# A change to a kernel

A Trainium2 kernel in raw Bass. Each change is traced through the code before it is run; then its result is given, and at the end why.

## The inputs

From the reference program:

~~~python
D_MODEL = 1024
BATCH = 1
SEQ = 512
DEPTH = 2
HEAD_DIM = 64
ATTN_HEADS = 8
ATTN_KV_HEADS = 2
ATTN_GROUP = ATTN_HEADS // ATTN_KV_HEADS
WINDOW = 128
ATTN_BLOCK = 128
ROPE_THETA = 10000.0
RET_HEADS = 4
RET_DK = 64
RET_DV = 64
RET_CHUNK = 128
GLA_HEADS = 4
GLA_DK = 32
GLA_DV = 64
GLA_CHUNK = 64
GLA_GATE_RANK = 16
GLA_GATE_NORMALIZER = 16.0
EPS = 1e-6
ATTN_W = ATTN_HEADS * HEAD_DIM
RET_W = RET_HEADS * RET_DV
GLA_W = GLA_HEADS * GLA_DV
D_MIX = ATTN_W + RET_W + GLA_W
IN_SIZES = (
    ATTN_HEADS * HEAD_DIM, ATTN_KV_HEADS * HEAD_DIM, ATTN_KV_HEADS * HEAD_DIM, ATTN_W,
    RET_HEADS * RET_DK, RET_HEADS * RET_DK, RET_HEADS * RET_DV, RET_W,
    GLA_HEADS * GLA_DK, GLA_HEADS * GLA_DK, GLA_HEADS * GLA_DV, GLA_W,
    GLA_GATE_RANK,
)
D_IN = sum(IN_SIZES)
IN_SPLITS = [int(s) for s in np.cumsum(IN_SIZES)[:-1]]
Q_BLOCK = 128
LN_EPS = 1e-5
RMS_EPS = 1e-5
N_BUCKETS = 32
MAX_DISTANCE = 2048
N_BIAS_COLS = 16
A_HEADS = 4
A_QK = 64
A_V = 128
D_V = 64
def setup_inputs(seed=0):
    out = dict(first_inputs(seed))
    for name, value in second_inputs(seed + 1).items():
        if name != "x":
            out[name + "_2"] = value
    return out
def setup_inputs(seed=0):
    import zlib
    import numpy as np
    out = dict(_drawn_inputs(seed))
    spreads = {}
    factors = {'pre_norm_gain': 3.238,
     'post_norm_gain': 5.763,
     'attn_sinks': 8.0,
     'gla_gate_b': 8.0,
     'gla_norm_gain': 7.901,
     'ev_lambda_2': 3.077,
     'ev_subln_2': 8.0,
     'od_cmp_pe_2': 7.821,
     'od_q_norm_2': 8.0,
     'od_kv_norm_2': 8.0,
     'ffn_conv_b_2': 8.0}
    for name, (base, spread) in spreads.items():
        noise = np.random.default_rng([zlib.crc32(name.encode()), seed]).standard_normal(out[name].shape)
        drawn = base * np.exp(spread * noise) if base else spread * noise
        out[name] = jnp.asarray(drawn.astype(out[name].dtype))
    for name, factor in factors.items():
        out[name] = (out[name] * factor).astype(out[name].dtype)
    return out
~~~

## The kernel

This version passes the check below. Parts that the changes do not touch are left out, as marked.

~~~python
from contextlib import ExitStack
import numpy as np
import concourse.bass as bass
from concourse import mybir
F32 = mybir.dt.float32
F32R = mybir.dt.float32r
I32 = mybir.dt.int32
ACT = mybir.ActivationFunctionType
ALU = mybir.AluOpType
AX = mybir.AxisListType
P = 128
T = 512
B = 128
# ... lines 14 to 24 left out
SLOTS = 4
# ... lines 26 to 40 left out
def constants():
# ... lines 42 to 74 left out
    for a, b, ok in VECS:
# ... lines 76 to 78 left out
        hot.append(h)
    out["onehot"] = np.concatenate(hot, 1)
    return {k: np.ascontiguousarray(v, dtype=f) for k, v in out.items()}
class Side:
    def __init__(self):
        self.given, self.taken, self.last = {}, {}, None
        self.job = self.seg = self.turn = self.group = self.sq = self.step = 0
# ... lines 86 to 91 left out
    def after(self, sem, n=1):
# ... lines 93 to 101 left out
def build(nc, io, cst, out, stop=None):
    ctx = ExitStack()
    with ctx:
# ... lines 105 to 112 left out
        Z = sb("Z", [NTILES, T])
        BIAS = sb("BIAS", [8 * HSPAN])
        RING = sb("RING", [2 * SLOTS, 8, P])
        S = sb("S", [2, WIDEST])
# ... lines 117 to 127 left out
        for halves, at in ((WHI, 0), (WLO, 2 * TILE)):
            halves.append(nc.alloc_sbuf_tensor_at(f"WTHIRD{at}", [P, 8, P], F32R, offset=ends["BIAS"] + at))
        MROPE = sb("MROPE", [2, T])
        MATS = sb("MATS", [8, P])
        SMALL = sb("SMALL", [1000])
# ... lines 133 to 149 left out
        PS = ctx.enter_context(nc.psum_tensor("PS", [P, 8, T], F32))
        SCR = nc.dram_tensor("bias_vectors", [16, VEC_LEN], F32, kind="Internal").ap()
        IDN, STACK, ROT32, ONES_D, ONES_64, ONES_128, ONES_384, ONES_256 = (MATS[:, i, :] for i in range(8))
        EPS6, EPS5, ONE = TINY[:, 0:1], TINY[:, 1:2], TINY[:, 2:3]
        FREQ, LATE = TINY[:, 4:6], TINY[:, 6:7]
        UNIT_MAX = [TINY[:, c:c + 8] for c in (56, 152, 104)]
        UNIT_DEN = [TINY[:, c:c + 8] for c in (64, 72, 80)]
        UNIT_RDEN = [TINY[:, c:c + 8] for c in (128, 136)]
# ... lines 158 to 188 left out
        KCB = Z[:, 30, 0:124]
        VC = SMALL[0:31, 576:704].rearrange("p (g d) -> p g d", g=2)
# ... lines 191 to 228 left out
        SE = [spare(f"SE{i}", ends["S"] + 4 * UNIT_AT[i], [UNIT_AT[i + 1] - UNIT_AT[i]]) for i in range(4)]
# ... lines 230 to 232 left out
        SE += [RS_WIDE if at is None else spare(f"SEODD{i}", at, [SE_WIDTH[UNIT_BLOCKS[i % 4]]]) for i, at in enumerate(SE_AT)]
# ... lines 234 to 251 left out
        at_scores, at_scaled, at_exp, at_probs, at_turned, at_turn_free, at_values, at_mixed = (
            sem(f"at_{n}") for n in ("scores", "scaled", "exp", "probs", "turned", "turn_free", "values", "mixed"))
# ... lines 254 to 258 left out
        swa_scores, swa_scaled, swa_exp, swa_recip, swa_probs, swa_turned, swa_turn_free, swa_values, swa_mixed = (
            sem(f"swa_{n}") for n in ("scores", "scaled", "exp", "recip", "probs", "turned", "turn_free", "values", "mixed"))
        ret_scores, ret_masked, ret_values, ret_mixed = (sem(f"ret_{n}") for n in ("scores", "masked", "values", "mixed"))
        gla_far, gla_far_free, gla_own, gla_near, gla_weighed, gla_values, gla_mixed, gla_sums = (
            sem(f"gla_{n}") for n in ("far", "far_free", "own", "near", "weighed", "values", "mixed", "sums"))
# ... lines 264 to 269 left out
        def at(part, d0):
# ... lines 271 to 276 left out
        def woven(jobs):
            got, due = [], []
            for j in jobs:
                got.append(j)
                got += due
                due = [j.pop("then")(j)] if "then" in j else []
            got += due
            banks = [j for j in got if j["kind"] != "N"]
# ... lines 285 to 289 left out
            return got
# ... lines 291 to 294 left out
        def turned_halves(jobs, cos, sin):
            return [dict(j, how="halves", then=lambda of: dict(kind="N", chunks=[], of=of, cos=cos, sin=sin, by="dve", how="turn"))
# ... lines 297 to 313 left out
        MOD_W = [spare(f"MODW{k}", at, [2048])[:, :] for k, at in enumerate(
# ... lines 315 to 327 left out
        def first_jobs(l):
# ... lines 329 to 336 left out
            jobs += [quarters(w, 3072, 16, z(GAT), [x[:, k, :].bitcast(F32) for x in (HI, LO) for k in range(KD)],
                              how="gates", l=l)]
# ... lines 339 to 346 left out
        QA, KA, VA, BQ, BK, BV = 0, 4, 8, 12, 18, 24
# ... lines 348 to 357 left out
        CQT, SK, WK, SV, WV, CQ, CKV, KR, QN, QR, KN, MV, CK, CV = 0, 4, 6, 8, 9, 10, 13, 15, 16, 20, 22, 26, 30, 32
        def odd_jobs():
# ... lines 360 to 366 left out
            gates = quarters(w, 1280, 32, z(QN), raw, how="copy")
            gates_turned = dict(kind="V", chunks=[], of=gates, by="act", how="sigmoid", to=GATES)
# ... lines 369 to 377 left out
            got = [ck, cv, cqt[0], cqt[1], windows, cqt[2], cq[0], cmp[0], cq[1], cmp[1], cq[2], cmp[2], ckv[0], cmp[3],
                   ckv[1], cmp[4], sk, cmp[5], sums[0], sums[1], wk, keys, cqt[3], stacked, normed, sv, turned, gates, wv,
                   sv_turned, gates_turned, wv_turned]
            return woven(got)
        def cmp_jobs():
            got = []
            for kv in range(2):
                w1 = io["od_cmp_w1_2"][0, kv]
                for h in range(2):
                    got.append(dict(kind="C", by="act", how="gelu", kv=kv, h=h,
                                    chunks=[[cols(w1, 128 * h, P, 0, 8)], [cols(w1, 128 * h, P, 8, 8)]]))
                part = cols(io["od_cmp_w2_2"][0, kv], 0, 64, 0, 2)
                got.append(dict(kind="C2", by="act", how="kct" if kv == 0 else "vc", kv=kv, back=1,
                                chunks=[[part, at(part, 64)] if kv == 0 else [part]]))
            return got
        def mla_jobs():
# ... lines 394 to 397 left out
            jobs = with_rope([job("F", [[at(cols(wq, (4 * t + i) * 96 + 64, 32, 0, 3), 32 * i) for i in range(4)]],
                                  src, z(QR + t)) for t in range(2)], ROT32, MROPE[:, 0, :], MROPE[:, 1, :]) + jobs
            jobs += [feat(wk, 128 * t, ksrc, z(KN + t), nk=2) for t in range(4)]
            jobs += [job("F", [[at(cols(wq, (2 * t + i) * 96, 64, 0, 3), 64 * i) for i in range(2)]], src, z(QN + t))
                     for t in range(4)]
            return woven(jobs)
        def up_jobs(l):
            w = io["ffn_w_up_2"][l]
            jobs = []
            for j in range(NF):
                jobs.append(feat(w, DFF + 128 * j, src, None, how="conv", j=j))
                jobs.append(feat(w, 128 * j, src, None, how="gate", by="dve", j=j))
# ... lines 410 to 417 left out
        def unit(groups, turns, values, dst, scale, joint=False, diff=False, gates=None, late=False):
            c, side, at = 0, any(g["side"] for g in groups), 0
            for g in groups:
                g["c"], c = c, c + g["n"]
            n_main = sum(not g["side"] for g in groups)
            softmaxes = []
            if joint:
                softmaxes = [(a, 0, c, a) for a in range(2)]
            else:
                for g in groups:
                    for a in range(2):
                        softmaxes.append((a, g["c"], g["n"], a if g["side"] else 2 * side + n_main * a + at))
                    at += not g["side"]
            return dict(groups=groups, turns=turns, values=values, dst=dst, scale=scale, joint=joint, diff=diff, gates=gates,
                        late=late, width=c, side=side, n_main=n_main, softmaxes=softmaxes)
        def group(q, k, n, bias, side=False):
            return dict(q=q, k=k, n=n, bias=bias, side=side)
        def fours(blocks):
            return [blocks[i:i + 4] for i in range(0, len(blocks), 4)]
# ... lines 437 to 440 left out
        def swa_pairs():
            got = []
            for t in range(4):
                for b in range(NB):
                    k0 = max(0, b - 1)
                    n = (b + 1 - k0) * B
                    got.append(dict(t=t, b=b, n=n, q=[half(AQ + t, h, b * B, B) for h in range(2)],
                                    k=[half(AK + (t // 2 + h) % 2, h, k0 * B, n) for h in range(2)], bias=WINDOW[:, 2 * B - n:2 * B],
                                    values=[ztok(AV, kb, 64 * (t // 2), 64) for kb in range(k0, b + 1)]))
            return got
# ... lines 451 to 454 left out
        def even_units():
            got = []
            for h0 in (0, 2):
                for b in UNIT_BLOCKS:
                    n = (b + 1) * B
                    bias = back(BFULL4[:, h0:h0 + 2, :], b * B + 127, n)
                    groups = [group([[half(QA + 2 * m + h0 // 2, h, b * B, B)] for h in range(2)],
                                    [[half(KA + 2 * m + h0 // 2, h, 0, n)] for h in range(2)], n, bias) for m in range(2)]
                    turns = fours([(a, kb * B, B) for kb in range(b + 1) for a in range(2)])
                    values = [(a, ztok(VA + h0 + a, kb, 0, P)) for kb in range(b + 1) for a in range(2)]
                    got.append(unit(groups, turns, values, H[:, h0:h0 + 2, b * B:b * B + B], 64 ** -0.5, diff=True))
            for t in range(2):
                for b in UNIT_BLOCKS:
                    groups, turns, values, c = [], [], [], 0
                    for br, view in ((0, BWIN), (1, BD4), (2, BD16)):
                        k0 = max(0, b - 1) if br == 0 else 0
                        n = (b + 1 - k0) * B
                        groups.append(group([[half(BQ + 2 * br + t, h, b * B, B)] for h in range(2)],
                                            [[half(BK + 2 * br + t, h, k0 * B, n)] for h in range(2)],
                                            n, back(view[:, 2 * t:2 * t + 2, :], (b - k0) * B + 127, n), side=br == 0))
                        for kb in range(k0, b + 1):
                            for a in range(2):
                                turns.append((a, c + (kb - k0) * B, B))
                                values.append((a, ztok(BV + 2 * br + t, kb, 64 * a, 64)))
                        c += n
                    got.append(unit(groups, fours(turns), values, H[:, 4 + t, b * B:b * B + B], 64 ** -0.5, joint=True))
            return got
        def odd_units():
            got = []
            for t in range(4):
                g = t // 2
                for b in UNIT_BLOCKS:
                    n = (b + 1) * B
                    q = [[half(CQT + t, h, b * B, B)] for h in range(2)]
                    rows = [slice(64 * a, 64 * a + 64) for a in range(2)]
                    groups = [group(Z[:, CQT + t, b * B:b * B + B], KCB[:, 62 * g:62 * g + 62], 31,
                                    back(BFULL8[:, 2 * t:2 * t + 2, :], B * b + 480, 31, 16), side=True)]
                    bias = back(BFULL8[:, 2 * t:2 * t + 2, :], B * b + 511, n)
                    groups += [group(q, [[Z[r, kt + (g + a) % 2, 0:n]] for a, r in enumerate(rows)], n, bias) for kt in (SK, WK)]
                    values = [(a, VC[:, g, :]) for a in range(2)]
                    turns = []
                    for br, vt in ((0, SV), (1, WV)):
                        for kb in range(b + 1):
                            for a in range(2):
                                turns.append((a, 31 + br * n + kb * B, B))
                                values.append((a, ztok(vt, kb, 64 * g, 64)))
                    gates = [GATES[:, b * 24 + br * 8 + 2 * t:b * 24 + br * 8 + 2 * t + 2] for br in range(3)]
                    got.append(unit(groups, [[(a, 0, 31) for a in range(2)]] + fours(turns), values,
                                    H[:, t, b * B:b * B + B], 64 ** -0.5, gates=gates, late=b == 0))
            for t in range(4):
                for b in UNIT_BLOCKS:
                    n = (b + 1) * B
                    r0 = [32 * ((2 * t + a) % 4) for a in range(2)]
                    q = [[half(QN + t, a, b * B, B), Z[r0[a]:r0[a] + 32, QR + t // 2, b * B:b * B + B]] for a in range(2)]
                    k = [[half(KN + t, a, 0, n), Z[r0[a]:r0[a] + 32, KR, 0:n]] for a in range(2)]
                    bias = back(CAUSAL, b * B + 127, n).unsqueeze(1).broadcast_to([P, 2, n])
                    turns = fours([(a, kb * B, B) for kb in range(b + 1) for a in range(2)])
                    values = [(a, ztok(MV + t, kb, 64 * a, 64)) for kb in range(b + 1) for a in range(2)]
                    got.append(unit([group(q, k, n, bias)], turns, values, H[:, 4 + t, b * B:b * B + B], 96 ** -0.5))
            return got
        LOWS_AT = {True: {17: (0, 1, 2, 3, 4)},
                   False: {22: (0,), 23: (1,), 24: (2,), 25: (3,), 28: (4,), 32: (5,), 33: (6,)}}
        HIGHS_AT = {True: {18: (0, 1), 19: (2, 3, 4)},
# ... lines 518 to 523 stand in the diff
            n_unit = n_score = n_scaled = n_exp = n_prob = n_value = 0
            mains, sides, filled = [], [], {}
            for u in UNITS["even_mix"] + UNITS["odd_mix"]:
                u["n"], n_unit = n_unit, n_unit + 1
                u["se"] = u["n"] % 4 if u["n"] < len(UNITS["even_mix"]) else 4 + u["n"] % 8
                u["before"] = filled.get(u["se"])
                filled[u["se"]] = u
                for g in u["groups"]:
                    seen = sides if g["side"] else mains
                    g["free"] = (seen[-1] if seen else 0) if g["side"] else (seen[-2] if len(seen) > 1 else 0)
                    g["bank"] = 4 if g["side"] else 2 * (len(mains) % 2)
                    n_score, n_scaled = n_score + 2, n_scaled + 2
                    g["ready"], g["count"] = n_score, n_scaled
                    seen.append(n_scaled)
                n_exp += len(u["softmaxes"])
                n_prob += len(u["softmaxes"]) if not u["diff"] else 4
                n_value += 2
                u["exps"], u["probs"], u["done"] = n_exp, n_prob, n_value
                u["maxima"] = [n_scaled - 1 + a for a in range(2)] if u["joint"] else \
                    [g["count"] - 1 + a for g in u["groups"] for a in range(2)]
# ... lines 544 to 550 stand in the diff
            places = {4 * pair + i for i in range(4)}
            return max(n for n, u in enumerate(units) if any((u["place"] + i) % 10 in places for i in range(len(u["turns"]))))
        stages = [("mod", 0)]
        for l in range(LAYERS):
            stages += [(s, l) for s in ("prenorm", "proj", "mix", "out")][0 if l else 1:]
        stages += [("even_in", 0), ("even_mix", 0), ("even_out", 0), ("up", 0), ("down", 0),
                   ("odd_in", 0), ("odd_up", 0), ("odd_mix", 0), ("odd_out", 0), ("up", 1), ("down", 1)]
        if stop:
            stages = stages[:stages.index(stop) + 1]
        else:
            stages += [("store", 0)]
        def jobs_of(s, l):
            plans = {"mix": lambda: mod_steps(l), "proj": lambda: first_jobs(l),
                     "out": lambda: out_jobs(io["w_out"][l], 8, "copy"), "even_in": even_jobs,
                     "even_out": lambda: out_jobs(io["ev_w_out_2"][0], 6, "res"),
                     "odd_in": odd_jobs, "odd_up": mla_jobs,
                     "odd_out": lambda: out_jobs(io["od_w_out_2"][0], 8, "res"),
                     "up": lambda: up_jobs(l), "down": lambda: down_jobs(l)}
            return plans[s]() if s in plans else []
        N_HI = sum(len(inputs_of(s)) for s, _ in stages if s != "store")
        LINEAR = ("proj", "out", "even_in", "even_out", "up", "down", "odd_in", "odd_up", "odd_out")
        BANKS = {"mod": len(VECTORS) + KD + len(HOT_CUTS), "mix": 4}
        IDLE = {"mod": 5, "prenorm": 4, "out": 6, "even_out": 7, "down": 7, "odd_out": 7, "odd_in": 3}
        HEADS_OF = {("up", 0): 0, ("odd_in", 0): 1, ("up", 1): 2, ("store", 0): 3}
        TAILS = ("out", "even_out", "down", "odd_out")
        HOLDS = ("proj", "even_in", "odd_up")
# ... lines 577 to 579 left out
        def squares_before(s, l):
            n = {"mod": KD, "mix": 4, "even_mix": 4, "odd_in": 5}
            return sum(KD if t in TAILS or (t, m) == ("prenorm", 1) else n.get(t, 0)
                       for t, m in stages[:stages.index((s, l))])
        def used_before(s, l):
            return sum(KD - 2 for t, _ in stages[:stages.index((s, l))] if t in TAILS + ("mod",))
# ... lines 586 to 589 left out
        def group_count(l, g):
            return sum(len(x) for x in GROUPS[:l]) + g + 1
        def steps_through(l, g):
            return KD + 3 + sum(len(mod_steps(x)) for x in range(l)) + sum(sum(x) for x in GROUP_STEPS[l][:g + 1])
        def split_chunks():
            c, landed, n_jobs, n_used, got = 0, [0] * SLOTS, 0, 0, []
            turn, freed = 0, [None, None, None]
            for s, l in stages:
                n_jobs += BANKS.get(s, 0)
                first = len(got)
                for j in jobs_of(s, l):
                    for i, parts in enumerate(j["chunks"]):
                        landed[c % SLOTS] += 16 * len(parts)
                        if j["kind"] == "F":
# ... lines 604 to 606 left out
                            third = (s, l) in THREE and len(got) == first + 1
                            pair, turn = (2, turn) if third else (turn, 1 - turn)
                            got.append((RING[:, c % SLOTS, 0:parts[0][2], :], (loaded[c % SLOTS], landed[c % SLOTS]), c,
# ... lines 610 to 613 left out
            return got
# ... lines 615 to 617 left out
        ROWS_IN = 16 * sum(len(g) for g in VECTORS[1:])
        block = ctx.enter_context(nc.Block())
        @block.gpsimd
        def _(pool):
# ... lines 622 to 629 left out
            with nc.allow_non_contiguous_dma(reason="small operands, a feature to a partition"):
# ... lines 631 to 645 left out
        def _(sp):
# ... lines 647 to 657 left out
            for s, l in stages:
                js = jobs_of(s, l)
                n_jobs += BANKS.get(s, 0)
                for n, j in enumerate(js):
                    for parts in j["chunks"]:
# ... lines 663 to 667 left out
                        if j["kind"] == "M":
                            n_mod += 1
                            sp.dma_start(RING[:, c % SLOTS].rearrange("p k n -> p (k n)"), parts[0][3]).then_inc(loaded[c % SLOTS], 16)
                            freed.append((mod_used, n_mod))
# ... lines 672 to 674 left out
                        if j["kind"] == "F":
                            n_split += 1
                            freed.append((w_split, n_split))
                        else:
                            freed.append((acc_ready, n_jobs + 1))
# ... lines 680 to 687 left out
        def _(pe):
# ... lines 689 to 694 left out
            def begin(by):
# ... lines 696 to 698 left out
                freed.append((frees[by], me.emptied[by]))
# ... lines 700 to 714 left out
            def first_jobs_of(jobs, n, lag, at_step, also):
                banks, at = [begin(j["by"]) for j in jobs], at_split[0]
# ... lines 717 to 720 left out
                for step in range(n + lag * (len(jobs) - 1)):
# ... lines 722 to 725 left out
                    for a, j in enumerate(jobs):
# ... lines 727 to 729 left out
                        if k == 0:
                            pe.wait_ge(w_split, at + a + 1)
                        ins = products(banks[a], pairs[at + a], k, k, k == n - 1, j["src"])
# ... lines 733 to 749 left out
            def linear(jobs, n_inputs, meet=None, lag=LAG, at_step=None, also=None, head=2):
# ... lines 751 to 754 left out
                for j in jobs:
# ... lines 756 to 773 left out
                    elif j["kind"] == "V":
                        tile, m = j["of"]["dst"], j["of"].get("m", P)
                        for b in range(NB):
                            ins = nc.tensor.transpose(bank[:, b * m:b * m + m], tile[:, b * B:b * B + B], IDN[0:m, 0:m])
                    elif j["kind"] == "F":
                        k, total = 0, sum(parts[0][2] for parts in j["chunks"])
# ... lines 780 to 826 left out
                for i in range(n):
                    bank = begin("act")
                    pe.wait_ge(sq_ready, squares + i + 1)
                    done(mm(bank, ones, of[:, i, :], start=True, stop=True))
            def attention(units):
                def scores(u, g):
                    if g["free"]:
                        pe.wait_ge(at_scaled, g["free"])
                    if u["gates"] and g["side"]:
                        mm(PS[:, g["bank"], 0:2 * g["n"]], g["q"], g["k"], start=True, stop=True).then_inc(at_scores, 2)
                        return
                    last = len(g["q"][0]) - 1
                    for k in range(last + 1):
                        for a in range(2):
                            out = PS[:, g["bank"], a * g["n"]:(a + 1) * g["n"]] if g["side"] else PS[:, g["bank"] + a, 0:g["n"]]
                            if g["side"] and a:
                                pe.wait_ge(at_scores, g["ready"] - 1)
                            ins = mm(out, g["q"][a][k], g["k"][a][k], start=(k == 0), stop=(k == last))
                            if k == last:
                                ins.then_inc(at_scores, 1)
                def turn(u, i):
                    if i == 0:
                        pe.wait_ge(at_probs, u["probs"])
                    at = u["turn"] + i
                    if turns_collected(at):
                        pe.wait_ge(at_turn_free, turns_collected(at))
# ... lines 853 to 859 stand in the diff
                    if u["n"]:
                        pe.wait_ge(at_mixed, u["n"])
                    blocks = [(ET_SLOTS[(u["place"] + i) % 10][0:w, x, :]) for i, four in enumerate(u["turns"])
                              for x, (a, c, w) in enumerate(four)]
                    last = len(blocks) - 2
                    for a in range(2) if u["diff"] else [None]:
                        for i, ((b, v), probs) in enumerate(zip(u["values"], blocks)):
                            if a is not None and b != a:
                                continue
                            out = PS[:, 7, b * B:b * B + B] if u["diff"] else PS[64 * b:64 * b + 64, 7, 0:B]
                            ins = mm(out, v, probs, start=(i < 2), stop=(i >= last))
                            if i >= last:
                                ins.then_inc(at_values, 1)
                def head_sums():
                    pe.wait_ge(at_scaled, units[-1]["groups"][-1]["count"])
                    for k in range(4):
                        pe.wait_ge(sq_ready, n_sq + k + 1)
                        ins = mm(PS[32 * k:32 * k + 32, 0, :], ONES_128[:, 0:32], SQ4[:, k, :], start=True, stop=True)
                    ins.then_inc(sub_sums, 1)
                def head_rstd():
                    pe.wait_ge(sub_rstd, 1)
                    for k in range(4):
                        r = slice(32 * k, 32 * k + 32)
                        ins = mm(PS[:, k, :], ONES_128[r, :], RSUB[r, :], start=True, stop=True)
                    ins.then_inc(sub_spread, 1)
                even = units is UNITS["even_mix"]
                n = len(units)
                for i in range(-1, n + 4):
                    turns = range(len(units[i - 3]["turns"])) if 0 <= i - 3 < n else []
                    groups = units[i + 1]["groups"] if i + 1 < n else []
                    for x in range(max(len(turns), len(groups))):
                        if x < len(turns):
                            turn(units[i - 3], x)
                        if x < len(groups):
                            scores(units[i + 1], groups[x])
                    if 0 <= i - 4 < n:
                        values(units[i - 4])
# ... lines 897 to 900 left out
            def swa_lane(l):
# ... lines 902 to 908 left out
                def turn(i):
# ... lines 910 to 913 left out
                    for a in range(2):
                        for c in range(nb):
                            ins = nc.tensor.transpose(PS[:, 4, (a * nb + c) * B:(a * nb + c + 1) * B],
                                                      pair_e(i % 3, a, 2 * B)[:, c * B:c * B + B], IDN)
                    ins.then_inc(swa_turned, 1)
                def values(i):
# ... lines 920 to 924 left out
                    for c in range(nb):
                        for a in range(2):
                            ins = mm(PS[64 * a:64 * a + 64, 5, 0:B], u["values"][c], PAIR_ET[:, i % 3, a, c, :],
# ... lines 928 to 932 left out
                for i in range(MIX_SLOTS):
                    if i + 1 < len(todo):
                        scores(i + 1)
                    if 0 <= i - 1 < len(todo):
                        turn(i - 1)
                    if i >= 2:
                        values(i - 2)
                    yield
            def state_lane(l):
# ... lines 942 to 995 left out
                def far(qb):
                    for jb in range(qb):
# ... lines 998 to 1001 left out
                        used.append((gla_far_free, 6 * l + (0, 0, 1, 3)[qb] + jb + 1))
                def own(qb):
# ... lines 1004 to 1010 left out
                    used.append((gla_weighed, NB * l + qb + 1))
# ... lines 1012 to 1018 left out
                def near_turned(qb):
                    pe.wait_ge(gla_kept, NB * l + qb + 1)
                    for t in range(4):
                        ins = nc.tensor.transpose(PS[:, 2 + len(used) % 2, t * P:t * P + P], GPROD[qb % 2][:, t, :], IDN)
                    ins.then_inc(gla_near, 1)
                    used.append((gla_weighed, NB * l + qb + 1))
# ... lines 1025 to 1119 left out
            for n_met, (s, l) in enumerate(stages, 1):
# ... lines 1121 to 1124 left out
                if s == "mod":
# ... lines 1126 to 1130 left out
                    done(nc.tensor.transpose(bank[:, 0:56], VROWS[0:56, 0:P], IDN[0:56, 0:56]))
# ... lines 1132 to 1149 left out
                    for k in range(KD):
                        bank = begin("dve")
                        for b in range(NB):
                            ins = nc.tensor.transpose(bank[:, b * B:b * B + B], XIN[:, b, k * P:k * P + P], IDN)
# ... lines 1154 to 1159 left out
                    for g, group in enumerate(VECTORS[1:], 1):
                        n = sum(n for _, n, _ in group)
                        bank = begin("act")
                        done(nc.tensor.transpose(bank[:, 0:n], VROWS[0:n, g * P:g * P + P], IDN[0:n, 0:n]))
# ... lines 1164 to 1186 left out
                elif s == "store":
                    for k in range(KD):
# ... lines 1189 to 1191 left out
                        for b in range(NB):
                            ins = nc.tensor.transpose(PS[:, k % 4, b * B:b * B + B], X[:, k, b * B:b * B + B], IDN)
# ... lines 1194 to 1205 left out
                for _ in range(IDLE.get(s, 0)):
                    mm(PS[:, 7, :], IDN, MATS[:, 0:4, :].rearrange("p a n -> p (a n)"), start=True, stop=True)
# ... lines 1208 to 1211 left out
        def _(act):
# ... lines 1213 to 1235 left out
            def inputs(tiles, added=False, first=0, to=HI):
                for k, t in enumerate(tiles, first):
                    if added:
                        act.wait_ge(normed, me.after(normed))
                    fn(to[:, k, :], t, ACT.Copy).then_inc(me.signals(hi_ready), 1)
# ... lines 1241 to 1251 left out
            def weights(upto):
                while n_hi[0] < min(upto, len(chunks)):
# ... lines 1254 to 1257 left out
                    fn(WHI[pair][:, 0:raw.shape[1], :], raw, ACT.Copy).then_inc(w_hi, 1)
# ... lines 1259 to 1264 left out
            def linear(jobs, l, tail=None, late=None, hold=False, early=False, three=False, to_three=False, loads=None):
                n, upto = 0, at_split[0] + sum(len(j["chunks"]) for j in jobs if j["kind"] == "F") if hold else len(chunks)
                weights(at_split[0] + 1)
                for i, j in enumerate(jobs):
# ... lines 1269 to 1303 left out
                    if how == "copy" and "scale" in j:
                        fn(j["dst"], bank[0:m, :], ACT.Copy, scale=j["scale"]).then_inc(me.signals(acc_free_act), 1)
                    elif how == "copy":
                        fn(j["dst"], bank, ACT.Copy).then_inc(me.signals(acc_free_act), 1)
                    elif how == "halves":
# ... lines 1309 to 1312 left out
                        for q in range(4):
                            other = 32 * (q ^ 1)
                            fn(to[32 * q:32 * q + 32, :], bank[other:other + 32, :], ACT.Copy).then_inc(me.signals(act_step), 1)
                        fn(j["dst"], bank, ACT.Copy).then_inc(me.signals(acc_free_act), 1)
                    elif how == "gates":
                        act.wait_ge(gates_open, j["l"] + 1)
                        for q in range(4):
                            r = slice(32 * q, 32 * q + m)
                            fn(j["dst"][r, :], bank[r, :], ACT.Copy).then_inc(me.signals(act_step if q < 3 else acc_free_act), 1)
                    elif how == "silu":
                        fn(j["dst"], bank, ACT.Silu).then_inc(me.signals(acc_free_act), 1)
                    elif how == "shift":
                        for a, to in enumerate((j["dst"], j["second"])):
                            r = slice(64 * a, 64 * a + 64)
                            fn(to[0:64, :], bank[r, :], ACT.Copy).then_inc(me.signals(act_step), 1)
                            fn(to[64:128, 0:T - 1], bank[r, 1:T], ACT.Copy) \
# ... lines 1329 to 1335 left out
                    elif how == "swap":
                        for a in range(2):
                            fn(j["second"][64 - 64 * a:128 - 64 * a, :], bank[64 * a:64 * a + 64, :], ACT.Copy) \
                                .then_inc(me.signals(act_step), 1)
                        fn(j["dst"], bank, ACT.Copy).then_inc(me.signals(acc_free_act), 1)
                    elif how == "sigmoid":
                        fn(j["to"], bank[:, 0:96], ACT.Sigmoid).then_inc(me.signals(acc_free_act), 1)
                    elif how == "turned":
                        fn(j["to"], bank[:, 0:j["to"].shape[1]], ACT.Copy).then_inc(me.signals(acc_free_act), 1)
# ... lines 1345 to 1347 left out
                    elif how == "kct":
                        fn(KCB, X[:, 0, 0:124], ACT.Copy, scale=0.0).then_inc(me.signals(act_step), 1)
                        act.wait_ge(*me.last)
                        for n in range(4):
                            g, a = n // 2, n % 2
                            r, c = slice(64 * a, 64 * a + 64), 62 * g + 31 * a
                            fn(KCB[r, c:c + 31], bank[r, 31 * g:31 * g + 31], ACT.Copy) \
                                .then_inc(me.signals(act_step if n < 3 else acc_free_act), 1)
                    elif how == "vc":
                        fn(VC, bank[0:31, 0:128].rearrange("p (g d) -> p g d", g=2), ACT.Copy) \
                            .then_inc(me.signals(acc_free_act), 1)
                    elif how == "conv":
                        fn(GPAD[:, n % 2, 2:T + 2], bank, ACT.Copy).then_inc(me.signals(acc_free_act), 1)
                        n += 1
                weights(min(at_split[0] + (3 if to_three else 2), upto))
                if tail is not None and jobs[0]["how"] == "res":
                    act.wait_ge(mean_ready, me.after(mean_ready))
                    fn(MEAN2, MEAN_PS, ACT.Square).then_inc(me.signals(mean_sq), 1)
                    me.after(msq_ready)
                    act.wait_ge(var_ready, me.after(var_ready))
                    rstd(RS, RS, EPS5)
                elif tail is not None:
                    act.wait_ge(msq_ready, me.after(msq_ready))
                    rstd(RS, MSQ_PS, EPS6)
            def attention(units):
                def exp(u, i):
                    act.wait_ge(at_scaled, u["maxima"][i])
                    a, c, w, at = u["softmaxes"][i]
                    c += a * u["width"]
                    x = SE[u["se"]][:, c:c + w]
                    fn(x, x, ACT.Exp, bias=UNIT_MAX[u["n"] % 3][:, at:at + 1], scale=-1.0,
                        accum_out=UNIT_DEN[u["n"] % 3][:, at:at + 1]).then_inc(at_exp, 1)
                def collect(u, i):
                    four, at, ring = u["turns"][i], u["turn"] + i, u["ring"] + i
                    w = four[0][2]
                    act.wait_ge(at_turned, at + 1)
# ... lines 1384 to 1390 stand in the diff
                    out = PS[:, 7, 0:2 * B].rearrange("p (a q) -> p a q", a=2) if u["diff"] else PS[:, 7, 0:B]
                    fn(u["dst"], out, ACT.Copy).then_inc(me.signals(at_mixed), 1)
                def squares():
                    act.wait_ge(*me.last)
                    for k in range(4):
                        fn(SQ4[:, k, :], H[:, k, :], ACT.Square).then_inc(me.signals(sq_ready), 1)
                def head_rstd():
                    act.wait_ge(sub_sums, 1)
                    fn(RSUB, PS[:, 0, :], ACT.Ln, bias=EPS5).then_inc(me.signals(act_step), 1)
                    act.wait_ge(*me.last)
                    fn(RSUB, RSUB, ACT.Exp, scale=-0.5).then_inc(me.signals(sub_rstd), 1)
                def high(k):
                    act.wait_ge(*me.last)
                    inputs([H[:, k, :]], even and k < 4, k, HI_MIXED)
                n, even = len(units), units is UNITS["even_mix"]
                for i in range(n + 5):
                    if 0 <= i - 5 < n:
                        mixed(units[i - 5])
                    if even and i == 13:
                        squares()
# ... lines 1411 to 1420 stand in the diff
                        high(k)
                    for c in range(2):
                        if i - 5 >= max(place_left(units, chunks[at_split[0] + a][3]) for a in range(c + 1)):
                            weights(at_split[0] + c + 1)
            def swa_lane(l):
                todo, n0 = swa_pairs(), 16 * l
                def exps(i):
                    n = todo[i]["n"] + 1
                    for a in range(2):
                        at = 2 * (i % 3) + a
                        act.wait_ge(swa_scaled, 2 * (n0 + i) + a + 1)
                        fn(pair_e(i % 3, a, n), PAIR_S[:, i % 3, a, 0:n], ACT.Exp, bias=NMAX[:, at:at + 1], scale=-1.0,
                            accum_out=DEN[:, at:at + 1]).then_inc(me.signals(swa_exp), 1)
                def collect(i):
                    nb = todo[i]["n"] // B
                    act.wait_ge(swa_turned, n0 + i + 1)
                    fn(PAIR_ET[:, i % 3, :, 0:nb, :], PS[:, 4, 0:2 * nb * B].rearrange("p (a b q) -> p a b q", a=2, b=nb), ACT.Copy) \
                        .then_inc(me.signals(swa_turn_free), 1)
                def mixed(i):
                    t, b = todo[i]["t"], todo[i]["b"]
                    act.wait_ge(swa_values, 2 * (n0 + i + 1))
                    fn(H[:, t, b * B:b * B + B], PS[:, 5, 0:B], ACT.Copy).then_inc(me.signals(swa_mixed), 1)
                def normalise(i):
                    n, r = todo[i]["n"], i % 3
                    act.wait_ge(swa_recip, n0 + i + 1)
                    for a in range(2):
                        e = pair_e(r, a, n)
                        fn(e, e, ACT.Copy, scale=RDEN[:, 2 * r + a:2 * r + a + 1]).then_inc(me.signals(swa_probs), 1)
                for i in range(MIX_SLOTS):
                    if 0 <= i - 1 < len(todo):
                        normalise(i - 1)
                    if i < len(todo):
                        exps(i)
# ... lines 1454 to 1459 left out
            def state_lane(l):
# ... lines 1461 to 1466 left out
                def running_sums():
                    bank = take()
                    fn(z(BT), bank, ACT.Copy).then_inc(me.signals(acc_free_act), 1)
# ... lines 1470 to 1474 left out
                def ret_mix(t):
                    act.wait_ge(ret_values, 2 * (8 * l + 4 * t + 4))
                    fn(H[:, 4 + t, :], PS[:, 6, :], ACT.Copy).then_inc(me.signals(ret_mixed), 1)
# ... lines 1478 to 1482 left out
                def far(qb):
                    for jb in range(qb):
                        act.wait_ge(gla_far, 6 * l + (0, 0, 1, 3)[qb] + jb + 1)
                        fn(GS[jb], PS[:, 2 + ((0, 2, 5, 9)[qb] + jb) % 2, :], ACT.Copy).then_inc(me.signals(gla_far_free), 1)
                def near_kept(qb):
                    act.wait_ge(gla_summed, NB * l + qb + 1)
                    fn(GPROD[qb % 2][:, 0:4, :], PS[:, 2 + ((0, 2, 5, 9)[qb] + qb + 1) % 2, :].rearrange("p (t j) -> p t j", t=4),
                       ACT.Copy).then_inc(gla_kept, 1)
                def mod_copied(g):
                    act.wait_ge(mod_used, steps_through(l, g))
                    rows = 32 * GROUPS[l][g][0]
                    fn(RS[0:rows, :], PS[0:rows, 7, :], ACT.Copy).then_inc(me.signals(mod_rows), 1)
                def gla_mix(qb):
                    act.wait_ge(gla_values, 2 * (NB * l + qb + 1))
                    fn(H[:, 6:8, qb * B:qb * B + B], PS[:, 6, 0:2 * B].rearrange("p (a i) -> p a i", a=2), ACT.Copy) \
# ... lines 1498 to 1561 left out
            def ret_kept(t):
                fn(RET_RS[:, t, :], take(), ACT.Copy).then_inc(me.signals(acc_free_act), 1)
# ... lines 1564 to 1573 left out
            for n_met, (s, l) in enumerate(stages, 1):
# ... lines 1575 to 1580 left out
                if s == "mod":
                    for c0, n, src in VECTORS[0]:
                        act.dma_start(VROWS[c0:c0 + n, 0:P], src).then_inc(first_in, 16)
                    act.dma_start(IDN, cst["mats"][:, 0, :]).then_inc(first_in, 16)
# ... lines 1585 to 1592 left out
                    fn(VEC[:, 0:56], bank[:, 0:56], ACT.Copy).then_inc(me.signals(acc_free_act), 1)
                    act.wait_ge(*me.last)
                    fn(CACT, CT, ACT.Silu).then_inc(c_ready, 1)
                    def hot(k):
                        c, w = HOT_CUTS[k]
                        bank = take()
                        fn(VECS_SB[:, c:c + w], bank[0:16, 0:w], ACT.Copy, scale=8.0).then_inc(me.signals(acc_free_act), 1)
# ... lines 1600 to 1611 left out
                    for group in VECTORS[1:]:
                        c0, n = group[0][0], sum(n for _, n, _ in group)
                        bank = take()
                        fn(VEC[:, c0:c0 + n], bank[:, 0:n], ACT.Copy).then_inc(me.signals(acc_free_act), 1)
# ... lines 1616 to 1621 left out
                    for j in range(2):
                        r = slice(32 * j, 32 * j + 1)
                        fn(MOD_ROWS[r, :], PS[r, 4, :], ACT.Copy).then_inc(me.signals(mod_rows), 1)
# ... lines 1625 to 1642 left out
                elif s == "store":
                    shifted(inputs_of(s), lambda k: LNB[:, 3, k:k + 1], False)
                    for k in range(KD):
                        me.emptied_by("act")
                        act.wait_ge(acc_ready, me.job)
                        fn(XIN[:, :, k * P:k * P + P], PS[:, k % 4, :].rearrange("p (b f) -> p b f", b=NB), ACT.Copy) \
# ... lines 1649 to 1676 left out
        def _(dve):
# ... lines 1678 to 1763 left out
            def linear(jobs, l, tail=None, hold=False, three=False, to_three=False):
                n, upto = 0, at_split[0] + sum(len(j["chunks"]) for j in jobs if j["kind"] == "F") if hold else len(chunks)
                weights(at_split[0] + 1)
                for i, j in enumerate(jobs):
# ... lines 1768 to 1778 left out
                    if j["kind"] == "N":
                        {"turn": turned_by_halves, "windows": windows, "norms": norms}[j["how"]](j)
# ... lines 1781 to 1816 left out
            def attention(units):
                def scaled(u):
                    if u["before"]:
                        dve.wait_ge(at_turned, u["before"]["turned"])
                    buf, nmax = SE[u["se"]][:, 0:2 * u["width"]].rearrange("p (a t) -> p a t", a=2), UNIT_MAX[u["n"] % 3]
                    if u["n"] >= 3:
                        dve.wait_ge(at_exp, every[u["n"] - 3]["exps"])
                    for n, g in enumerate(u["groups"]):
                        dve.wait_ge(at_scores, g["ready"])
                        for a in range(2):
                            at = u["softmaxes"][a if u["joint"] else 2 * n + a][3]
                            score = PS[:, g["bank"], a * g["n"]:(a + 1) * g["n"]] if g["side"] else PS[:, g["bank"] + a, 0:g["n"]]
                            first = HUGE
                            if u["joint"] and n:
                                dve.wait_ge(at_scaled, g["count"] - 3 + a)
                                first = nmax[:, at:at + 1]
                            nc.vector.tensor_tensor_reduce(buf[:, a, g["c"]:g["c"] + g["n"]], score, g["bias"][:, a, :], -u["scale"],
                                                           first, ALU.add, ALU.min, nmax[:, at:at + 1]).then_inc(at_scaled, 1)
                def normalise(u):
                    buf, den, rden = SE[u["se"]], UNIT_DEN[u["n"] % 3], UNIT_RDEN[u["n"] % 2]
                    dve.wait_ge(at_exp, u["exps"])
# ... lines 1838 to 1840 left out
                    if u["gates"]:
                        tt(rden[:, 0:2], rden[:, 0:2], u["gates"][0], ALU.mult).then_inc(me.signals(dve_step), 1)
                        for br in (1, 2):
                            tt(rden[:, br + 1:br + 4:2], rden[:, br + 1:br + 4:2], u["gates"][br], ALU.mult) \
# ... lines 1845 to 1849 left out
                    if u["diff"]:
                        w = u["width"] // 2
                        for a in range(2):
                            e = buf[:, a * u["width"] + w:a * u["width"] + 2 * w]
                            ts(e, e, rden[:, 2 * a + 1:2 * a + 2], LAM, ALU.mult, ALU.mult).then_inc(me.signals(at_probs), 1)
                        dve.wait_ge(*me.last)
                        for a in range(2):
                            e0, e1 = (buf[:, a * u["width"] + m * w:a * u["width"] + m * w + w] for m in range(2))
                            stt(e0, e0, rden[:, 2 * a:2 * a + 1], e1, ALU.mult, ALU.add).then_inc(me.signals(at_probs), 1)
                        return
                    for a, c, w, at in u["softmaxes"]:
                        c += a * u["width"]
                        ts(buf[:, c:c + w], buf[:, c:c + w], rden[:, at:at + 1], None, ALU.mult).then_inc(me.signals(at_probs), 1)
# ... lines 1863 to 1867 left out
                n, every, even = len(units), UNITS["even_mix"] + UNITS["odd_mix"], units is UNITS["even_mix"]
                for i in range(n + 2):
                    if i < n:
                        scaled(units[i])
                    if i >= 2:
                        normalise(units[i - 2])
# ... lines 1874 to 2086 left out
            def angles(which):
# ... lines 2088 to 2091 left out
                for n in which:
                    r, c, turns = z(23 + 3 * n), z(24 + 3 * n), z(25 + 3 * n)
# ... lines 2094 to 2096 left out
                    ts(turns, r, float(1 / (2 * np.pi)), whole, ALU.mult, ALU.add).then_inc(me.signals(dve_step), 1)
                    dve.wait_ge(*me.last)
                    ts(turns, turns, whole, None, ALU.subtract).then_inc(me.signals(dve_step), 1)
                    for part in parts:
                        dve.wait_ge(*me.last)
                        stt(r, turns, -part, r, ALU.mult, ALU.add).then_inc(me.signals(dve_step), 1)
# ... lines 2103 to 2280 left out
~~~

## The check

Each version is built for the chip and then run in the instruction-level simulator with its race detector on. The run must end, and the outputs must be finite and agree with the reference within bounds. A version can fail by a data race, a semaphore race, a deadlock, NaN or inf, wrong values, a read of memory that it has not written, or a refusal by the build. The simulator fills memory that was never written with NaN and refuses most reads of bytes that still belong to an earlier tile. The race detector takes semaphore waits and drains, with what follows from them, as order. Queue order serves between TensorE's matmuls and transposes, except in the row-tile case below; on another engine it does not order a compute instruction's write after an earlier compute instruction's read, whatever the distance. It also counts as data races, when nothing orders them, two engines on one PSUM bank and 32-partition quadrant, reads included; two matmuls from different row tiles of one tiling mode into one bank and quadrant; and two Pool instructions in which different Q7 cores both read or both write the same 16 partitions, the cores being counted from each operand's start partition. A wait on an engine's compute instruction covers its earlier compute instructions. Most reads of SBUF or PSUM bytes last written under another tensor's name are refused, padding included.

## Change 1, to the kernel above

~~~diff
--- before.py
+++ after.py
@@ -518,6 +518,9 @@
                     False: {21: (0,), 22: (1,), 23: (2,), 24: (3,), 26: (4,), 30: (5,), 34: (6,)}}
         UNITS = {"even_mix": even_units(), "odd_mix": odd_units()}
         OWNER, TURN_BANK = [], []
+        def turn_place(at, w, x, n):
+            c = 2 * B if TURN_BANK[at] == 4 else 0
+            return PS[0:w, TURN_BANK[at], c + x * B:c + x * B + n * B]
         def turns_collected(at):
             return max((n + 1 for n in range(at) if TURN_BANK[n] == TURN_BANK[at]), default=0)
         def count_units():
@@ -544,7 +547,9 @@
                 u["turn"], u["ring"] = len(TURN_BANK), len(OWNER)
                 u["place"] = u["ring"] + (4 if u["n"] < len(UNITS["even_mix"]) else 0)
                 OWNER.extend([u] * len(u["turns"]))
-                TURN_BANK.extend(5 + (u["turn"] + i) % 2 for i in range(len(u["turns"])))
+                for i in range(len(u["turns"])):
+                    small = u["gates"] and i == 0
+                    TURN_BANK.append(4 if small else 5 + sum(b != 4 for b in TURN_BANK) % 2)
                 u["turned"] = len(TURN_BANK)
         count_units()
         def place_left(units, pair):
@@ -853,7 +858,7 @@
                     buf = SE[u["se"]]
                     for x, (a, c, w) in enumerate(u["turns"][i]):
                         c += a * u["width"]
-                        ins = nc.tensor.transpose(PS[0:w, TURN_BANK[at], x * B:x * B + B], buf[:, c:c + w], IDN)
+                        ins = nc.tensor.transpose(turn_place(at, w, x, 1), buf[:, c:c + w], IDN)
                     ins.then_inc(at_turned, 1)
                 def values(u):
                     pe.wait_ge(at_turn_free, u["turned"])
@@ -1384,7 +1389,7 @@
                     if ring >= 10:
                         act.wait_ge(at_values, OWNER[ring - 10]["done"])
                     fn(ET_SLOTS[(u["place"] + i) % 10][0:w, 0:len(four), :],
-                        PS[0:w, TURN_BANK[at], 0:len(four) * B].rearrange("p (x q) -> p x q", x=len(four)), ACT.Copy) \
+                        turn_place(at, w, 0, len(four)).rearrange("p (x q) -> p x q", x=len(four)), ACT.Copy) \
                         .then_inc(at_turn_free, 1)
                 def mixed(u):
                     act.wait_ge(at_values, u["done"])
@@ -1411,10 +1416,10 @@
                     exps = range(len(units[i - 1]["softmaxes"])) if 0 <= i - 1 < n else []
                     turns = range(len(units[i - 3]["turns"])) if 0 <= i - 3 < n else []
                     for x in range(max(len(exps), len(turns))):
+                        if x < len(exps):
+                            exp(units[i - 1], x)
                         if x < len(turns):
                             collect(units[i - 3], x)
-                        if x < len(exps):
-                            exp(units[i - 1], x)
                     if even and i == 16:
                         head_rstd()
                     for k in HIGHS_AT[even].get(i, ()):
~~~

### Trace

**Step 1. The hunks.**
- Hunk 1 adds `turn_place`. For a turn whose `TURN_BANK[at]` is 4 it returns columns from `2 * B` = 256 of PSUM bank 4; otherwise it returns columns from 0 of banks 5 and 6.
- Hunk 2 changes how `TURN_BANK` is filled. The first turn of a unit with `gates` gets bank 4, and the rest alternate 5/6 by a count of the non-4 entries.
- Hunk 3 makes the PE transpose write through `turn_place`.
- Hunk 4 makes the ACT `collect` read through `turn_place`.
- Hunk 5 puts `exp(units[i - 1], x)` ahead of `collect(units[i - 3], x)` on ACT.

**Step 2. Shapes and bounds.** A gated first turn is `[(a, 0, 31) for a in range(2)]`: two transposes of [128, 31] into [31, 128]. They land in bank 4 columns 256:384 and 384:512. `collect` takes `c:c + 2 * B` = 256:512 with w = 31. Everything is inside one 512-column bank, written before it is read, and the views match.

**Step 3. Bank counting.** For even units no entry is 4, so `sum(...)` equals `len(TURN_BANK)` and the 5/6 pattern is as before. For gated units, `turns_collected(at)` finds the last turn of the same bank, and ACT collects in turn order, so `at_turn_free` >= n+1 is meaningful for each bank. Reuse between two turns is closed by this wait.

**Step 4. Does hunk 5 make a cycle?** ACT iteration i takes exp of unit i-1 before collecting i-3. That exp needs DVE `scaled(i-1)`, which needs scores of i-1 from PE iteration i-2. PE iteration i-2 interleaves turns of unit i-5, collected in ACT iteration i-2, already past. DVE reaches `scaled(i-1)` after `normalise(i-4)`, whose exps came in ACT iteration i-3. `u["before"]["turned"]` is for a unit 4 or 8 back (in the odd stage, 8 back once that buffer has been filled there). No cycle appears.

**Step 5. Who else uses bank 4 in `odd_mix`?** `g["bank"] = 4 if g["side"]`. The gated unit's side group is `n=31`, so one matmul writes `PS[:, 4, 0:62]` over 128 partitions. DVE reads `PS[:, g["bank"], a * g["n"]:(a + 1) * g["n"]]` in `tensor_tensor_reduce`. The columns 0:62 and 256:512 are disjoint, but the Trainium skill's PSUM page states the collision rule by bank and quadrant, not by address. Partitions 0 to 30 of the transpose lie in quadrant 0, which the DVE read also covers.

**Step 6. Is the transpose ordered against the DVE score read?** PE, middle iteration i = 3 of `odd_mix`:
- Iteration 2 issued `scores` of unit 3, side group first. Its result waits in bank 4 for DVE.
- Iteration 3 begins with `turn(units[0], 0)`. It waits `at_probs` >= unit 0's `probs`, and `at_turn_free` for an earlier bank-4 turn, of which there is none.
- DVE order is scaled(2), normalise(0), scaled(3). The `at_probs` target is met by the last `ts` of normalise(0), and scaled(3) then starts by reading bank 4.

Has PE waited for `at_scaled` of unit 3's side group? That wait is the `free` of unit 4's side group, which is issued after `turn(units[0], 0)` in the same x = 0 trip. The main groups of unit 3 waited on `seen[-2]`, which are unit 2's mains. So nothing orders the PE write to bank 4 after DVE's read of bank 4. DVE in turn waits only `at_scores` and an older `at_turned`. The two run at about the same moment.

**Step 7. ACT's read of bank 4.** `collect(units[0], 0)` waits `at_turned`. PE's next instruction in trip x = 0 is unit 4's side score into bank 4, which waits only `at_scaled` of unit 3's side group. `at_turn_free` for unit 0's first turn is not awaited before it. A PE write against an ACT read of bank 4 is therefore unordered too. ACT's collect against DVE's read of side scores has no edge either. Hunk 5 pushes the collect later, behind an exp, which widens that window.

**Step 8. First and last trips.** For i = -1 to 2 no turn is issued, so bank 4 holds only scores. Conflicts recur while turns of gated units overlap side scores, up to the turn of unit 12 beside the read of unit 15. The later MLA units have no side group. Even units never get a bank-4 turn.

**Step 9. Weighing.** Indices, counts, legality and progress all close. The bank sharing does not: PE's transpose of unit 0 into bank 4 against DVE's read of unit 3's side scores in bank 4, quadrant 0, with no wait between them. It occurs on the ordinary schedule, and disjoint columns do not help. Values would probably be right in a plain run, so the race detector's report is expected first.

Verdict before the run: it fails with a data race (chance of passing: 3 in 100).

### Result

The version failed with a data race.

~~~text
PsumBankConflict: PSUM bank conflict (core 0): PE WRITE(PS) and the earlier DVE READ(PS) both use PSUM bank 4, partitions 0-31, and nothing orders them: the earlier instruction is DVE instruction #1303 and engine PE is only synchronized with DVE instructions through #1300.
Prior Instruction I-16567 : DVE TENSOR_TENSOR_REDUCE_ADD_MIN out=[dt.float32@SEODD3_87_set+799:[[1600, 128], [1, 31]], dt.float32@TINY_71_set+153:[[160, 128], [1, 1]]] in=[dt.float32@PS_set+2079:[[4096, 128], [1, 31]], dt.float32@BIAS_52_set+1632:[[7168, 128], [-16, 31]], 300000000000000000000000000000000000000, -0.125] isa_opcode=174 verify=True op_name=TENSOR_TENSOR_REDUCE_ADD_MIN rd1_en=True subdim=0 shape=CustomDveShape.TTSS imm2=0.0 row=1 perf_max=0 stateful=False 
Current Instruction I-7902 :  PE Matmult wait:S[at_probs]>=54 out=[dt.float32@PS_set+2304:[[4096, 31], [1, 128]]] in=[dt.float32@MATS_68_set:[[1024, 128], [1, 128]], dt.float32@SEODD0_84_set:[[1088, 128], [1, 31]]] start_tensor_calc=True stop_tensor_calc=True is_transpose=True tile_size=(128, 32) tile_position=(0, 0) 
~~~

## Trying a fix

Steps 6 and 7 found this. PS_set+2304 is column 256 of bank 4, where PE transposes unit 0 after `at_probs` >= 54; PS_set+2079 is column 31, read by DVE #1303 for `SEODD3`. PE is ordered only through #1300. Both directions of sharing need waits.

~~~diff
--- before.py
+++ after.py
@@ -835,5 +835,10 @@
                     done(mm(bank, ones, of[:, i, :], start=True, stop=True))
             def attention(units):
+                side_scores, small_turns = [], []
                 def scores(u, g):
+                    if g["side"]:
+                        if small_turns:
+                            pe.wait_ge(at_turn_free, small_turns[-1])
+                        side_scores.append(g["count"])
                     if g["free"]:
                         pe.wait_ge(at_scaled, g["free"])
@@ -856,4 +861,7 @@
                     if turns_collected(at):
                         pe.wait_ge(at_turn_free, turns_collected(at))
+                    if TURN_BANK[at] == 4:
+                        pe.wait_ge(at_scaled, side_scores[-1])
+                        small_turns.append(at + 1)
                     buf = SE[u["se"]]
                     for x, (a, c, w) in enumerate(u["turns"][i]):
~~~

The transpose now follows DVE's last read of the newest side scores, and the next side score follows ACT's collect, which also orders that collect against both neighbouring DVE reads. The new risk is a cycle: the awaited `scaled` needs scores from PE's previous iteration and older exps, and the awaited collect follows only an exp of an earlier unit, so none appears. Left-out lines around the banks at the stage's edges remain a smaller risk. Chance of passing: 88 in 100.

The patched version passed the check.

The run confirms that both waits together pass the check and that no cycle arises; the version was not run on a chip. The patch cures the fault and keeps bank 4 and hunk 5. PE gives up the overlap of a small turn with the neighbouring side-score reads. The forecast's "follows only an exp of an earlier unit" is false: ACT's `mixed` and, for `ring >= 10`, a wait on `at_values` also precede that collect. The `at_turn_free` wait was not tested alone.

## Why change 1 failed

The deciding rule is that of the Trainium skill's PSUM page: two engines must be kept apart by bank and quadrant, and disjoint columns do not help. Before the change, side scores had bank 4 to themselves, guarded by `g["free"]`, and turns had banks 5 and 6, guarded by `turns_collected`.

On a chip an actual overlap raises `PSUM_COLLISION` and can corrupt the read, per that page.

The trace in hindsight. Step 6 decided it, naming the exact pair, and the result confirms that pair. Its sentence that DVE "waits only `at_scores` and an older `at_turned`" is false: `scaled` of unit 3 also waits for `at_exp` of unit 0, and it has no `at_turned` wait, because `SEODD3` was not filled before. Neither point orders the pair, since `normalise(0)` had already met that `at_exp` count. The ACT conflicts of step 7 follow from the printed waits but were not reported. The patched version orders them too, since the transpose waits for the earlier DVE reads and the next side score waits for the collect. Step 7's widened window and step 9's "Values would probably be right in a plain run" are guesses, not run; for a chip, the PSUM page says colliding reads mostly return wrong data. The patched version keeps `exp` ahead of `collect` and ends its run, so step 4's finding of no cycle holds even with the two added waits.

To carry over. When a change moves a PSUM write into the unused columns of a bank, list every engine that touches that bank and quadrant, and check that waits, with what follows from them, order each pair of accesses from two different engines. Here the turn's `at_probs` wait named a unit three earlier than the one whose scores were being read.
